# A change to a kernel

A Trainium2 kernel in raw Bass. Each change is traced through the code before it is run; then its result is given, and at the end why.

## The inputs

From the reference program:

~~~python
D_MODEL = 1024
BATCH = 1
SEQ = 512
DEPTH = 1
CHUNK = 64
LEFT_CHUNKS = 8
HEAD_DIM = 64
N_HEADS_A = 8
N_HEADS_B = 8
WIDTH_A = N_HEADS_A * HEAD_DIM
WIDTH_B = N_HEADS_B * HEAD_DIM
MAX_REL = 128
N_REL = 2 * MAX_REL + 1
QUERY_BLOCK = 128
D_FF = 2816
CONV_WIDTH = 3
IN_WIDTH = 3 * WIDTH_A + 3 * WIDTH_B + 2 * D_MODEL
EPS = 1e-6
PLE_DIM = 256
HG_HEADS = 4
HG_DK = 128
HG_DV = 128
HG_KW = HG_HEADS * HG_DK
HG_VW = HG_HEADS * HG_DV
HG_CHUNK = 64
FOX_HEADS = 8
FOX_DH = 64
FOX_W = FOX_HEADS * FOX_DH
FOX_BLOCK = 128
D_FF_2 = ((-(-8 * D_MODEL // 3) + 255) // 256) * 256
OFF_HG_Q = 0
OFF_HG_F = OFF_HG_Q + HG_KW
OFF_HG_I = OFF_HG_F + HG_KW
OFF_HG_G = OFF_HG_I + HG_VW
OFF_FOX_Q = OFF_HG_G + HG_VW
OFF_FOX_K = OFF_FOX_Q + FOX_W
OFF_FOX_V = OFF_FOX_K + FOX_W
OFF_FOX_F = OFF_FOX_V + FOX_W
OFF_GATE = OFF_FOX_F + FOX_HEADS
IN_COLS = OFF_GATE + 2 * D_MODEL
_drawn_inputs = setup_inputs
def setup_inputs(seed=0):
    out = dict(first_inputs(seed))
    for name, value in second_inputs(seed + 1).items():
        if name != "x":
            out[name + "_2"] = value
    return out
def setup_inputs(seed=0):
    import zlib
    import numpy as np
    out = dict(_drawn_inputs(seed))
    spreads = {}
    factors = {'norm1_g': 5.031,
     'q_norm_g': 8.0,
     'k_norm_g': 8.0,
     'rel_bias': 4.553,
     'norm2_g': 3.615,
     'ffn_conv_b': 7.32,
     'norm_mix_g_2': 6.45,
     'hg_lb_logits_2': 8.0,
     'hg_onorm_g_2': 8.0,
     'fox_q_norm_g_2': 21.637,
     'fox_k_norm_g_2': 8.0,
     'norm_ffn_g_2': 18.077,
     'norm_ple_g_2': 64.0,
     'p_2': 2.67,
     'w_ple_gate_2': 3.974,
     'w_ple_proj_2': 2.673}
    for name, (base, spread) in spreads.items():
        noise = np.random.default_rng([zlib.crc32(name.encode()), seed]).standard_normal(out[name].shape)
        drawn = base * np.exp(spread * noise) if base else spread * noise
        out[name] = __import__('jax').numpy.asarray(drawn.astype(out[name].dtype))
    for name, factor in factors.items():
        out[name] = (out[name] * factor).astype(out[name].dtype)
    return out
~~~

## The kernel

This version passes the check below. Parts that the changes do not touch are left out, as marked.

~~~python
import concourse.bass as bass
from concourse import mybir
from contextlib import ExitStack
F32 = mybir.dt.float32
F32R = mybir.dt.float32r
U32 = mybir.dt.uint32
ALU = mybir.AluOpType
ACT = mybir.ActivationFunctionType
AX = mybir.AxisListType
P = 128
S = 512
TB = S // P
D = 1024
DC = D // P
FF = 2816
FC = FF // P
NH = 8
HD = 64
HH = 4
CH = 64
NREL = 257
EPS = 1e-6
NEG = -1e30
SPLIT_SLOTS = 8
RAW_SLOTS = 4
LEVELS = (32, 16, 8, 4, 2, 1)
STEPS = TB * NH
ADDED = 6
LAG = 3
class Phase:
    def __init__(self, name, kc, groups):
        self.name, self.kc, self.groups = name, kc, groups
PHASES = [Phase(*a) for a in (
# ... lines 34 to 39 left out
PH = {}
# ... lines 41 to 46 left out
SLOTS = _slot
OWNER = {name: "adad" for name in ("qB", "kB", "vB", "qA", "kA", "vA", "hi", "fq", "fk", "fv")}
# ... lines 49 to 53 left out
def taken_before(name, g, who):
    total = 0
    for p in PHASES:
        per = OWNER[p.name].count(who)
        if p.name == name:
            return g * per + total if per else total
        total += per * p.groups
    raise KeyError(name)
def previous_group(name, g):
    if g:
        return name, g - 1
    i = PHASES.index(PH[name])
    return (PHASES[i - 1].name, PHASES[i - 1].groups - 1) if i else None
def first_bank(name, g):
    return 4 if (name, g) in (("down1", 0), ("down2", 0), ("pproj", 1)) else 0
def by_tile(name, g):
    return 4 if name in ("out1", "out2", "down1", "down2", "pgate") and g == 1 else 1
def make_schedule():
    s = []
    def run(names, plan=(), fill=True):
        behind = {}
        for at, step in plan:
            behind.setdefault(at, []).append(step)
        n = 0
        for name in names:
            name, _, only = name.partition(":")
            p = PH[name]
            for g in range(p.groups) if not only else [int(only)]:
                for k in range(p.kc):
                    s.append(("slot", name, g, k))
                    if fill and k < p.kc - by_tile(name, g):
                        s.append(("fill", name, g, k))
                    if k == p.kc - 1 and (by_tile(name, g) == 1 or name == "pgate"):
                        s.append(("take", name, g, 0, 4))
                        if fill:
                            s.append(("fill", name, g, k))
                    s.extend(behind.pop(n, ()))
                    n += 1
        assert not behind, behind
    def attention(kind, first, last):
        room = [min(i, STEPS - 1) // NH + 3 for i in range(STEPS + LAG + 3)]
        return [(first + sum(room[:i]) * (last - first + 1) // sum(room), ("att", kind, i))
                for i in range(len(room))]
    def head_norms(q, k, first, first_k):
        tiles = [(at + n, x, n) for x, at in ((q, first), (k, first_k)) for n in range(4)]
        return sorted([(at + 2, ("scale", x, n)) for at, x, n in tiles]
                      + [(at, ("square", x, n)) for at, x, n in tiles], key=lambda x: x[0])
    def residual(name, norm, plan=(), meanwhile=None):
        run([name + ":0"])
        run([name + ":1"], [(1 + j // 2, (what, norm, j)) for j in range(4) for what in ("x_square", "x_add")]
            + list(plan))
        s.extend([("take", name, 1, 0, 1), ("x_square", norm, 4),
                  ("take", name, 1, 1, 2), ("x_square", norm, 5), ("x_add", norm, 4),
                  ("take", name, 1, 2, 3), ("x_square", norm, 6), ("x_add", norm, 5),
                  ("take", name, 1, 3, 4), ("sumsq", norm, 0), ("x_square", norm, 7),
                  ("sumsq", norm, 6), ("sumsq", norm, 7)] + [("warm", norm)] * (meanwhile is None))
        fills = [("fill", name, 1, k) for k in range(PH[name].kc - by_tile(name, 1), PH[name].kc)]
        s.append(("norm", norm, 0))
        if meanwhile:
            run([meanwhile], fill=False)
            name, _, g = meanwhile.partition(":")
            fills += [("fill", name, int(g), k) for k in range(PH[name].kc)]
        s.extend([*fills[:2], ("norm", norm, 1), *fills[2:]])
    s.append(("start",))
    s.extend([("sumsq", 0, 0), ("vec", 0), ("warm", 0), ("norm", 0, 0), ("prefill", 4), ("prefill", 5),
              ("norm", 0, 1), ("prefill", 6), ("prefill", 7)])
    run(["qB", "kB", "vB"], [(16, ("vec", 1))])
    run(["qA", "kA", "vA", "gateB", "branchB", "gateA"],
        attention("B", 0, 23) + head_norms("qA", "kA", 24, 28) + attention("A", 34, 62))
    run(["branchA"])
    residual("out1", 1)
    s.append(("up", "up1"))
    residual("down1", 2, [(4, ("foxw",))])
    levels = []
    for x in range(7):
        levels.append((2 + 3 * x, ("hg_mm", x)))
        if x < 5:
            levels.append((2 + 3 * x, ("hg_prep", x + 1)))
        levels.append((2 + 3 * x, ("hg_merge", x)))
        if x < 5:
            levels.append((2 + 3 * x, ("hg_qk", x + 1)))
    run(["hf", "hq"], [(7, ("hg_decay",)), (15, ("hg_prep", 0)), (15, ("hg_qk", 0))])
    run(["hi", "hg", "fq", "fk", "fv", "gateH", "branchH", "gateF"],
        [(0, ("foxf", 0)), (1, ("foxf", 1)), (5, ("foxf", 2))] + levels
        + [(19 + i, ("hg_scale", i)) for i in range(4)] + [(24, ("hg_kt",))]
        + [(25 + c, ("hg_state", c)) for c in range(7)]
        + [(32 + 2 * p, ("hg_out", p)) for p in range(TB + 1)]
        + head_norms("fq", "fk", 25, 34) + [(42, ("foxc",))]
        + attention("F", 46, 79))
    run(["branchF"])
    residual("out2", 3)
    s.append(("up", "up2"))
    residual("down2", 4, [(4, ("pT",))], "pproj:0")
    run(["pproj:1", "pgate"], [(5 + j, ("xback", j)) for j in range(8)])
    return s
SCHEDULE = make_schedule()
def bank_uses():
    use, count = {}, [0] * 8
    def take(key, bank):
        use[key] = (bank, count[bank])
        count[bank] += 1
    for x in SCHEDULE:
        if x[0] == "start":
            for j in range(4, 8):
                take(("x", j), j)
        elif x[0] in ("vec", "warm"):
            take(x, 5)
        elif x[0] == "sumsq" and x[2] == 0:
            take(("norm", x[1]), 4)
        elif x[0] == "scale":
            take(x, 6)
        elif x[0] == "foxf" and x[1] != 1:
            take(x, 5)
        elif x[0] == "att":
            kind, i = x[1:]
            if i < STEPS:
                take(("sc", kind, i), 4 + i % 2)
            if 0 <= i - LAG < STEPS:
                take(("pt", kind, i - LAG), 6)
            j = i - LAG - 1
            if 0 <= j < STEPS and j % NH == 0:
                take(("out", kind, j // NH), 7)
            j = i - LAG - 2
            if j > 0 and j % NH == 0:
                take(("ot", kind, j // NH - 1), 4 + (i + 1) % 2)
# ... lines 179 to 203 left out
USE = bank_uses()
def square_indices():
    index, n = {}, 0
    for x in SCHEDULE:
        if x[0] == "x_square" and x[2] > 0:
            n += 1
            index[("x_add" if x[2] < ADDED else "sumsq", *x[1:])] = n
        elif x[0] == "square":
            n += 1
            index[("scale", *x[1:])] = n
    return index
SQUARE = square_indices()
CONSUMER = {n: step for step, n in SQUARE.items()}
SUMMED = [step for step in SQUARE if step[0] != "x_add"]
def two_block_kernel(nc, a, out):
    ctx = ExitStack()
    with ctx:
        KB = 1024
# ... lines 222 to 224 left out
        def place(name, shape, dt=F32, offset=None):
            n = 4
            for d in shape[1:]:
                n *= d
            if offset is None:
                offset = at[0]
                at[0] += n + (-n % 64)
            return nc.alloc_sbuf_tensor_at(name, shape, dt, offset=offset)
# ... lines 233 to 245 left out
        vec = place("vec", [P, 53 + 176])
        qk_gain = place("qk_gain", [P, 2])
        lb = place("lb", [P, 6, HH])
# ... lines 249 to 261 left out
        U = at[0]
        assert U + 112 * KB <= nc.sbuf_usable_end, (U, nc.sbuf_usable_end)
        def u(name, kb, shape, dt=F32):
            return place(name, shape, dt, offset=U + kb * KB)
# ... lines 266 to 270 left out
        vrows = u("vrows", 16, [P, 3, P])
# ... lines 272 to 281 left out
        after = [u(f"after{i}", 84 + 2 * i, [P, S]) for i in range(2)]
# ... lines 283 to 296 left out
        state = u("state", 0, [P, NH, S])
# ... lines 298 to 301 left out
        ptok = u("ptok", 100, [P, TB, 256])
        pT_hi = u("pT_hi", 88, [P, 2, S], F32R)
        pT_lo = u("pT_lo", 92, [P, 2, S], F32R)
        pproj = u("pproj", 0, [P, 8, S])
        xback = u("xback", 48, [P, 8, S])
        otok = u("otok", 32, [P, 8, S])
        ps = [ctx.enter_context(nc.psum_tensor(f"bank{i}", [P, S], F32)) for i in range(8)]
        bias_dram = nc.dram_tensor("bias_ext", (NH, 640), F32, kind="Internal").ap()
        c_dram = nc.dram_tensor("c_neg", (NH, S), F32, kind="Internal").ap()
        def sem(name):
            return ctx.enter_context(nc.semaphore(name))
        raw_full = [sem(f"raw_full{i}") for i in range(RAW_SLOTS)]
        hi_full, lo_full = sem("hi_full"), sem("lo_full")
        slot_used = sem("slot_used")
        tile_done = sem("tile_done")
        taken = {"a": sem("taken_act"), "d": sem("taken_dve")}
        act_seq, dve_seq, pool_seq = sem("act_seq"), sem("dve_seq"), sem("pool_seq")
        bank_free = {b: sem(f"bank_free{b}") for b in range(4, 8)}
        const_ready = sem("const_ready")
        const_dve = sem("const_dve")
        x_full = [sem(f"x_full{tb}") for tb in range(TB)]
        gain_full = sem("gain_full")
        vec_full, rb_full, bias_full, small_full = (sem(n) for n in (
            "vec_full", "rb_full", "bias_full", "small_full"))
        vec_done, x_odd, rb_ready, scratch_full = (sem(n) for n in (
            "vec_done", "x_odd", "rb_ready", "scratch_full"))
        xt_done = sem("xt_done")
        x_ready = sem("x_ready")
        sq_ready, sq_used = sem("sq_ready"), sem("sq_used")
        added = sem("added")
        diag_ready, x_sums = sem("diag_ready"), sem("x_sums")
        x_mean, rstd_ready = sem("x_mean"), sem("rstd_ready")
        hf_ready, hhi_ready = sem("hf_ready"), sem("hhi_ready")
        hlo_ready = [sem("hlo_even"), sem("hlo_odd")]
        qkrs_ready = sem("qkrs_ready")
        qk_ready = {n: sem(f"{n}_ready") for n in ("qA", "kA", "fq", "fk")}
        A = {}
        for kind in "BAF":
            A[kind] = {n: sem(f"{n}{kind}") for n in (
                "sc_done", "s_ready", "p_ready", "tr_done", "pv_done", "ot_ready", "ot_done",
                "yhi", "ylo", "keep_ready", "beta_ready", "after_ready")}
        mix_ready, mixhi_ready, mixlo_ready = sem("mix_ready"), sem("mixhi_ready"), sem("mixlo_ready")
        up_sem = {n: {k: sem(f"{n}_{k}") for k in (
            "first", "conv1", "conv2", "silu", "prod", "hi", "lo")} for n in ("up1", "up2")}
        hgs = {n: sem(f"hg_{n}") for n in (
            "lb", "lb_exp", "fg", "k", "log", "b", "diff", "exp", "Q", "K", "lev_done", "merged", "zero",
            "eb", "el", "kt_done", "kt", "u_done", "state", "o_done", "o_sq", "o_ms", "o_rs",
            "o_tok", "ot_done", "y", "yhi", "ylo", "scale", "kd")}
        ff = {n: sem(f"fox_{n}") for n in (
            "w_hi", "w_lo", "mm", "x", "l", "c", "ct", "saved", "rows")}
        p_full, p_done, p_hi, p_lo = (sem(n) for n in ("p_full", "p_done", "p_hi", "p_lo"))
        xback_done, xback_ready = sem("xback_done"), sem("xback_ready")
        out_ready, out_full = sem("out_ready"), sem("out_full")
        def gate(name, j):
            return sig[name][j // 4][:, j % 4, :]
        def of_level(lev, t):
            if lev == 6:
                return t
            m = LEVELS[lev]
            return t.rearrange("p (n w) -> p n w", w=2 * m)[:, :, m:]
        def in_query_order(name, n, bank):
            if name != "qA":
                return qk1[name][:, n, :], bank
            return (qk1[name][:, n, :].rearrange("p (b t) -> p b t", t=P)[:, :, ::-1],
                    bank.rearrange("p (b t) -> p b t", t=P))
        def x_out(e, odd, copy):
            for j in (4 + odd, odd, 2 + odd, 6 + odd):
                e.wait_ge(xt_done, j + 1)
                copy(xT[:, j, :], ps[j][:, :])
                if j >= 4:
                    e.nop().then_inc(bank_free[j], 1)
        def h_rest(e, norm, j):
            e.wait_ge(hhi_ready, norm * DC + j + 1)
            e.tensor_tensor(h_lo[:, j, :], work[j % 2][:, :], h_hi[:, j, :].bitcast(F32), ALU.subtract).then_inc(hlo_ready[j % 2], 1)
        def h_done(e, norm, j):
            e.wait_ge(hlo_ready[j % 2], (norm * DC + j) // 2 + 1)
        def kinds(kind):
            return {"B": ("qB", "kB", "vB", yB), "A": ("qA", "kA", "vA", yA), "F": ("fq", "fk", "fv", yF)}[kind]
        def slots_used(e, name, g, k):
            p = PH[name]
            if k == p.kc - 1:
                e.wait_ge(tile_done, (g + (p.group0 + 1)) * 4)
            else:
                before = p.slot0 - p.group0
                e.wait_ge(slot_used, g * (p.kc - 1) + (before + k + 1))
        def tile_ready(e, name, g, n):
            e.wait_ge(tile_done, g * 4 + (PH[name].group0 * 4 + n + 1))
        def tile_taken(e, name, g, n):
            who = OWNER[name][n]
            e.wait_ge(taken[who], taken_before(name, g, who) + (OWNER[name][:n + 1].count(who)))
        def bank_wait(e, key):
            b, n = USE[key]
            if n:
                e.wait_ge(bank_free[b], n)
            return ps[b]
        def source(name, k, cols):
            r = slice(k * P, (k + 1) * P)
            win = {"qA": 0, "kA": 512, "vA": 1024, "qB": 1536, "kB": 2048, "vB": 2560,
                   "gateA": 3072, "gateB": 4096}
            win2 = {"hq": 0, "hf": 512, "hi": 1024, "hg": 1536, "fq": 2048, "fk": 2560, "fv": 3072,
                    "gateH": 3592, "gateF": 4616}
            rest = {"branchA": "w_branch_a", "branchB": "w_branch_b", "out1": "w_out",
                    "down1": "w_ffn_down", "branchH": "w_branch_a_2", "branchF": "w_branch_b_2",
                    "out2": "w_out_2", "down2": "w_ffn_down_2", "pgate": "w_ple_gate_2",
                    "pproj": "w_ple_proj_2"}
            if name == "up1":
                w = a["w_ffn_up"][0].rearrange("k (t c) -> k t c", t=2)
                return [(slice(0, 512), w[r, :, bass.ds(cols * 256, 256)])]
            if name == "up2":
                return [(slice(0, 256), a["w_ffn_gate_2"][0][r, bass.ds(cols * 256, 256)]),
                        (slice(256, 512), a["w_ffn_up_2"][0][r, bass.ds(cols * 256, 256)])]
            if name in win:
                w, c0 = a["w_in"][0], win[name]
            elif name in win2:
                w, c0 = a["w_in_2"][0], win2[name]
            else:
                w, c0 = a[rest[name]][0], 0
            return [(slice(0, 512), w[r, c0 + cols * 512:c0 + (cols + 1) * 512])]
        block = ctx.enter_context(nc.Block())
        @block.sync
        def _(e):
            for tb in range(TB):
                e.dma_start(xtok[:, tb, :], a["x"][0, tb * P:(tb + 1) * P, :]).then_inc(x_full[tb], 16)
            e.dma_start(vrows[0:8, 0, :], a["norm1_g"].rearrange("a (r c) -> (a r) c", c=P)).then_inc(gain_full, 16)
            def small_loads():
                gains = ("norm1_g", "norm2_g", "norm_mix_g_2", "norm_ffn_g_2", "norm_ple_g_2")
                for i, n in enumerate(gains):
                    if i:
                        yield e.dma_start(vrows[8 * i:8 * i + 8, 0, :], a[n].rearrange("a (r c) -> (a r) c", c=P)).then_inc(vec_full, 16)
                for i, n in enumerate(("q_norm_g", "k_norm_g", "fox_q_norm_g_2", "fox_k_norm_g_2")):
                    yield e.dma_start(vrows[40 + i:41 + i, 0, :].rearrange("a (t c) -> a t c", t=2),
                                a[n][:, None, :].to_broadcast([1, 2, HD])).then_inc(vec_full, 16)
                yield e.dma_start(vrows[44:45, 0, :], a["hg_onorm_g_2"]).then_inc(vec_full, 16)
                yield e.dma_start(vrows[45:53, 0, :], a["hg_lb_logits_2"].rearrange("a (r c) -> (a r) c", c=P)).then_inc(vec_full, 16)
                cw = a["ffn_conv_w"][0].rearrange("t (r c) -> t r c", c=P)
                for t in range(3):
                    row = 44 * (t % 2)
                    yield e.dma_start(vrows[row:row + 44, 1 + t // 2, :], cw[t]).then_inc(vec_full, 16)
                yield e.dma_start(vrows[44:88, 2, :], a["ffn_conv_b"][0].rearrange("(r c) -> r c", c=P)).then_inc(vec_full, 16)
                yield e.dma_start(rb[:, :], a["rel_bias"][0]).then_inc(rb_full, 16)
                yield e.dma_start(fbias[:, :], a["fox_f_bias_2"].rearrange("a h -> h a")).then_inc(small_full, 16)
                with nc.allow_non_contiguous_dma(reason="eight columns of the fused input projection"):
                    yield e.dma_start(wf_raw[:, :, :], a["w_in_2"][0][:, 3584:3592].rearrange("(k p) c -> p k c", p=P)).then_inc(small_full, 16)
            small = small_loads()
            def load(name, g, k, s):
                pos = (PH[name].slot0 + (g * PH[name].kc if isinstance(g, int) else 0) + k)
                if not (isinstance(g, int) and pos < RAW_SLOTS):
                    e.wait_ge(hi_full, s - (RAW_SLOTS - 1))
                    e.wait_ge(lo_full, s - (RAW_SLOTS - 1))
                pos %= RAW_SLOTS
                parts = source(name, k, g)
                for cols, src in parts:
                    dst = w_raw[:, pos, cols]
                    if name == "up1":
                        dst = dst.rearrange("p (t c) -> p t c", t=2)
                    e.dma_start(dst, src).then_inc(raw_full[pos], 32 // len(parts))
            for i, p in enumerate(PHASES):
                if p.name in ("up1", "up2"):
                    with e.Fori(0, p.groups) as g:
                        for k in range(p.kc):
                            load(p.name, g, k, g * p.kc + (p.slot0 + k))
                else:
                    for g in range(p.groups):
                        for k in range(p.kc):
                            load(p.name, g, k, p.slot0 + g * p.kc + k)
# ... lines 467 to 483 left out
        def _(e):
            seq = [0]
            def link(ins):
                seq[0] += 1
                ins.then_inc(pool_seq, 1)
                e.wait_ge(pool_seq, seq[0])
            def lo(pos, s):
                e.wait_ge(hi_full, s + 1)
                e.tensor_tensor(w_lo[:, pos % SPLIT_SLOTS, :], w_raw[:, pos % RAW_SLOTS, :],
                                w_hi[:, pos % SPLIT_SLOTS, :].bitcast(F32), ALU.subtract).then_inc(lo_full, 1)
# ... lines 494 to 515 left out
            for x in SCHEDULE:
# ... lines 517 to 534 left out
                elif x[0] == "att" and x[1] == "B" and 0 <= x[2] - 1 < STEPS:
                    i, n = x[2] - 1, ((x[2] - 1) // NH + 1) * P
                    e.wait_ge(A["B"]["beta_ready"], i + 1)
                    e.wait_ge(A["B"]["after_ready"], i + 1)
                    w = work[i % 4]
                    e.tensor_tensor(w[:, 0:n], w[:, 0:n], after[i % 2][:, 0:n], ALU.mult).then_inc(A["B"]["p_ready"], 1)
                elif x[0] == "hg_decay":
                    e.wait_ge(x_ready, 3 * DC)
                    e.memset(hK[:, :, :], 0.0).then_inc(hgs["zero"], 1)
                elif x[0] == "hg_qk":
                    m = LEVELS[x[1]]
                    k_, e_, o_ = (t[:, :, :].rearrange("p h (n w) -> p (h n) w", w=2 * m)[:, :, 0:m] for t in (hk, hE, hK))
                    e.wait_ge(hgs["zero"], 1)
                    e.wait_ge(hgs["exp"], x[1] + 1)
                    if x[1]:
                        e.wait_ge(hgs["lev_done"], HH * x[1])
                    e.tensor_tensor(o_, k_, e_, ALU.mult).then_inc(hgs["K"], 1)
        def tokens_of(y, kind, qb):
            first = qb * P
            if kind == "A":
                return y[:, :, first + P - 1:(first - 1 if first else None):-1]
            return y[:, :, first:first + P]
        def att_act(e, kind, i):
            a_, ring = A[kind], work[i % 4]
            n = (i // NH + 1) * P
            if i < STEPS and kind == "B":
                e.wait_ge(a_["s_ready"], i + 1)
                if i >= 2:
                    e.wait_ge(a_["after_ready"], i - 1)
                e.activation(keep[i % 2][:, 0:n], ring[:, 0:n], ACT.Sigmoid, scale=-1.0).then_inc(a_["keep_ready"], 1)
                e.activation(ring[:, 0:n], ring[:, 0:n], ACT.Sigmoid).then_inc(a_["beta_ready"], 1)
            elif i < STEPS:
                k = 0 if kind == "A" else 1
                e.wait_ge(a_["s_ready"], i + 1)
                e.activation(ring[:, 0:n], ring[:, 0:n], ACT.Exp, scale=-1.0 if kind == "A" else 1.0,
                             bias=mneg[:, k, i:i + 1], accum_out=rsum[:, k, i:i + 1]).then_inc(a_["p_ready"], 1)
            j = i - LAG - 2
            if j > 0 and j % NH == 0:
                qb = j // NH - 1
                e.wait_ge(a_["ot_done"], qb + 1)
                b, use = USE[("ot", kind, qb)]
                y = kinds(kind)[3]
                e.activation(tokens_of(y[0], kind, qb), ps[b][:, :].rearrange("p (c t) -> p c t", c=4),
                             ACT.Copy).then_inc(a_["yhi"], 1)
        def pt_out(e, kind, j, copy):
            a_ = A[kind]
            n = (j // NH + 1) * P
            e.wait_ge(a_["tr_done"], j + 1)
            if j >= 2:
                e.wait_ge(a_["pv_done"], j - 1)
            b, use = USE[("pt", kind, j)]
            copy(work[4 + j % 2][:, 0:n], ps[b][:, 0:n]).then_inc(bank_free[b], 1)
        def conv_col(tap, tile, half):
            return bass.ds(tile + (53 + 44 * tap + FC * half), 1) if not isinstance(tile, int) else \
                slice(53 + 44 * tap + FC * half + tile, 54 + 44 * tap + FC * half + tile)
        def up_act(e, name, hi):
            p, q = PH[name], up_sem[name]
            def group(g, u_):
# ... lines 593 to 597 left out
                if name == "up1":
                    for n in range(4):
# ... lines 600 to 602 left out
                        e.activation(acc[:, n, :], ps[banks + n][:, :], ACT.Identity,
                                     bias=vec[:, conv_col(3, g * 2 + n % 2, n // 2)],
                                     scale=vec[:, conv_col(2, g * 2 + n % 2, n // 2)]).then_inc(q["first"], 1)
                    for n in range(2):
                        e.wait_ge(taken["d"], taken_before(name, g, "d") + n + 1)
# ... lines 608 to 620 left out
        def up_groups(e, p, group):
            group(0, 0)
            group(1, 1)
            with e.Fori(1, p.groups // 2) as it:
                group(it * 2, 0)
                group(it * 2 + 1, 1)
            group(p.groups - 1, 0)
        @block.scalar
        def _(e):
            seq = [0]
            def link(ins):
                seq[0] += 1
                ins.then_inc(act_seq, 1)
                e.wait_ge(act_seq, seq[0])
            def hi(pos, s, name=None, g=None, k=None):
                r = pos % RAW_SLOTS
                e.wait_ge(raw_full[r], (s - pos) * (32 // RAW_SLOTS) + 32 * (pos // RAW_SLOTS + 1))
                if name:
                    slots_used(e, name, g, k)
                e.activation(w_hi[:, pos % SPLIT_SLOTS, :], w_raw[:, r, :], ACT.Copy).then_inc(hi_full, 1)
            table = [None]
            def uses(name):
                if table[0] != name:
                    e.preload_act_table_set(name + "_and_others")
                table[0] = name
            sq_n = [0]
            def squares_used(n):
                step = CONSUMER[n]
                if step[0] == "x_add":
                    e.wait_ge(added, step[2] + ADDED * (step[1] - 1) + 1)
                else:
                    e.wait_ge(sq_used, SUMMED.index(step) + 1)
            def square(src):
                n = sq_n[0]
                sq_n[0] += 1
                if n >= 2:
                    squares_used(n - 1)
                e.activation(sq_ring[n % 2][:, :], src, ACT.Square).then_inc(sq_ready, 1)
            for x in SCHEDULE:
# ... lines 660 to 683 left out
                elif what == "norm":
                    if x[2] == 0:
# ... lines 686 to 691 left out
                        e.nop().then_inc(bank_free[4], 1)
                        e.activation(work[2][:, :], work[3][:, :], ACT.Exp, scale=-0.5).then_inc(rstd_ready, 1)
                    for j in range(4 * x[2], 4 * x[2] + 4):
                        e.wait_ge(hf_ready, x[1] * DC + j + 1)
                        e.activation(h_hi[:, j, :], work[j % 2][:, :], ACT.Copy).then_inc(hhi_ready, 1)
                elif what == "take":
# ... lines 698 to 702 left out
                    for n in range(first, end):
# ... lines 704 to 707 left out
                        if name in ("qB", "kB", "qA", "kA", "fq", "fk"):
                            o, i_ = in_query_order(name, n, bank)
                            e.activation(o, i_, ACT.Copy, scale=HD ** -0.5 if name == "qB" else 1.0).then_inc(taken["a"], 1)
                        elif name in vtok:
                            e.activation(vtok[name][:, n, :], bank, ACT.Copy).then_inc(taken["a"], 1)
# ... lines 713 to 724 left out
                    if name in ("branchA", "branchF"):
                        for n in range(4):
                            j = 4 * g + n
                            e.wait_ge(mix_ready, (DC if name == "branchF" else 0) + j + 1)
                            e.activation(h_hi[:, j, :], gate("gateA" if name == "branchA" else "gateF", j), ACT.Copy).then_inc(mixhi_ready, 1)
                elif what == "square":
                    tile_taken(e, x[1], 0, x[2])
                    square(qk1[x[1]][:, x[2], :])
                elif what == "scale":
# ... lines 734 to 743 left out
                    e.nop().then_inc(bank_free[b], 1)
                    e.activation(t[:, :], t[:, :], ACT.Exp, scale=-0.5).then_inc(qkrs_ready, 1)
                elif what == "att":
                    uses("sigmoid" if x[1] == "B" else "natural_log_exp")
# ... lines 748 to 829 left out
                    e.tensor_scalar(o, i_, HD ** -0.5 if name == "qB" else 1.0, None,
                                    ALU.mult).then_inc(taken["d"], 1)
# ... lines 832 to 860 left out
                    e.tensor_tensor(h_lo[:, j, :], gate("gateA" if name == "branchA" else "gateF", j),
                                    h_hi[:, j, :].bitcast(F32), ALU.subtract).then_inc(mixlo_ready, 1)
        def att_dve(e, kind, i, link):
# ... lines 864 to 880 left out
            if i < STEPS:
# ... lines 882 to 885 left out
                if kind == "B":
# ... lines 887 to 889 left out
                    e.nop().then_inc(bank_free[b], 1)
                    e.nop().then_inc(a_["s_ready"], 1)
                elif kind == "A":
                    if i == 0:
# ... lines 894 to 898 left out
                    e.nop().then_inc(bank_free[b], 1)
                    e.nop().then_inc(a_["s_ready"], 1)
                else:
                    if i == 0:
# ... lines 903 to 906 left out
                    link(e.tensor_tensor(ring[:, n - P:n], ring[:, n - P:n], causal[:, :], ALU.add))
                    e.tensor_reduce(mneg[:, 1, i:i + 1], ring[:, 0:n], axis=AX.X, op=ALU.max, negate=True).then_inc(a_["s_ready"], 1)
            j = i - LAG - 1
            if 0 <= j < STEPS and j % NH == NH - 1:
                q = j // NH
                e.wait_ge(a_["pv_done"], j + 1)
                if q:
                    e.wait_ge(a_["ot_done"], q)
                b, use = USE[("out", kind, q)]
                o3 = work[6][:, :].rearrange("p (h d) -> p h d", h=NH)
# ... lines 917 to 924 left out
                e.nop().then_inc(bank_free[b], 1)
                e.nop().then_inc(a_["ot_ready"], 1)
            j = i - LAG - 2
            if j > 0 and j % NH == 0:
                q = j // NH - 1
                e.wait_ge(a_["yhi"], q + 1)
                b, use = USE[("ot", kind, q)]
                y = kinds(kind)[3]
                link(e.tensor_tensor(tokens_of(y[1], kind, q), ps[b][:, :].rearrange("p (c t) -> p c t", c=4),
                                     tokens_of(y[0], kind, q).bitcast(F32), ALU.subtract))
                e.nop().then_inc(bank_free[b], 1)
                e.nop().then_inc(a_["ylo"], 1)
        def up_dve(e, name):
            p, q = PH[name], up_sem[name]
# ... lines 939 to 969 left out
        def hg_dve(e, x, link):
            blocks = lambda t, w: t[:, :, :].rearrange("p h (n w) -> p (h n) w", w=w)
            if x[0] == "hg_decay":
                e.wait_ge(hgs["lb_exp"], 1)
                link(e.tensor_tensor(lb[:, 3, :], lb[:, 1, :], lb[:, 2, :], ALU.add))
                link(e.reciprocal(lb[:, 3, :], lb[:, 3, :]))
# ... lines 976 to 981 left out
                link(e.tensor_scalar(hk[:, :, :], hE[:, :, :], -1.0, 1.0, ALU.mult, ALU.add))
                e.nop().then_inc(hgs["fg"], 1)
                e.wait_ge(hgs["log"], 1)
                for h in range(HH):
                    ins = e.tensor_tensor_scan(hb[:, h, :], chunk_start[:, :], hE[:, h, :], 0.0, ALU.mult, ALU.add)
                link(ins)
                link(e.memset(hS[:, :, :], 0.0))
            elif x[0] == "hg_prep":
# ... lines 990 to 996 left out
                link(e.tensor_tensor(e_[:, :, m:], b_[:, :, m:], mid, ALU.subtract))
                e.nop().then_inc(hgs["diff"], 1)
            elif x[0] == "hg_qk":
                lev, m = x[1], LEVELS[x[1]]
                q_, e_, Q_ = (blocks(t, 2 * m) for t in (hq, hE, hQ))
                e.wait_ge(hgs["exp"], lev + 1)
                if lev:
                    e.wait_ge(hgs["lev_done"], HH * lev)
                else:
                    e.wait_ge(hgs["zero"], 1)
                    tile_taken(e, "hq", 0, 3)
                e.tensor_tensor(Q_[:, :, m:], q_[:, :, m:], e_[:, :, m:], ALU.mult).then_inc(hgs["Q"], 1)
            elif x[0] == "hg_merge":
                lev = x[1]
                for h in range(HH):
                    b, use = USE[("lev", lev, h)]
                    e.wait_ge(hgs["lev_done"], HH * lev + h + 1)
                    e.wait_ge(const_ready, 2)
                    mask = of_level(lev, level_mask[:, lev, :].bitcast(U32))[:, None]
# ... lines 1016 to 1018 left out
            elif x[0] == "hg_scale":
                last = lambda t: blocks(t, CH)[:, :, CH - 1:CH]
                if x[1] == 0:
                    e.wait_ge(hgs["lev_done"], HH * 6)
                    e.tensor_tensor(blocks(hK, CH), last(hb).to_broadcast([P, HH * S // CH, CH]), blocks(hb, CH), ALU.subtract).then_inc(hgs["kd"], 1)
                elif x[1] == 1:
                    e.wait_ge(hgs["eb"], 1)
                    e.tensor_tensor(hQ[:, :, :], hq[:, :, :], hE[:, :, :], ALU.mult).then_inc(hgs["scale"], 1)
                elif x[1] == 2:
                    e.tensor_copy(decay[:, :, :].rearrange("p h c -> p (h c)")[:, :, None], last(hE)).then_inc(hgs["scale"], 1)
                else:
                    e.wait_ge(hgs["el"], 1)
                    e.tensor_tensor(hK[:, :, :], hK[:, :, :], hk[:, :, :], ALU.mult).then_inc(hgs["scale"], 1)
            elif x[0] == "hg_state":
                c = x[1]
                b, use = USE[("st", c)]
                e.wait_ge(hgs["u_done"], c + 1)
                if c == 0:
                    link(e.tensor_copy(state[:, 1, :], ps[b][:, :]))
# ... lines 1038 to 1043 left out
                e.nop().then_inc(bank_free[b], 1)
                e.nop().then_inc(hgs["state"], 1)
            elif x[0] == "hg_out":
                if x[1] < TB:
                    pr = x[1]
                    b, use = USE[("ho", pr)]
                    e.wait_ge(hgs["o_sq"], pr + 1)
                    e.tensor_reduce(hstat[:, pr, 0, :], work[0][:, :].rearrange("p (h v) -> p h v", h=HH), axis=AX.X, op=ALU.add).then_inc(hgs["o_ms"], 1)
                    e.wait_ge(hgs["o_rs"], pr + 1)
                    if pr:
                        e.wait_ge(hgs["ot_done"], pr)
                    link(e.tensor_tensor(work[1][:, :].rearrange("p (h v) -> p h v", h=HH), ps[b][:, :].rearrange("p (h v) -> p h v", h=HH),
                                         hstat[:, pr, 2, :][:, :, None].to_broadcast([P, HH, P]), ALU.mult))
                    e.nop().then_inc(bank_free[b], 1)
                    e.nop().then_inc(hgs["o_tok"], 1)
                if x[1] > 0:
                    pr = x[1] - 1
                    b, use = USE[("hot", pr)]
                    e.wait_ge(hgs["ot_done"], pr + 1)
                    tile_taken(e, "hg", 0, 3)
                    c = slice(pr * P, (pr + 1) * P)
# ... lines 1065 to 1068 left out
                    e.nop().then_inc(hgs["y"], 1)
                    e.wait_ge(hgs["yhi"], pr + 1)
                    e.tensor_tensor(yH[1][:, :, c], w3, yH[0][:, :, c].bitcast(F32), ALU.subtract).then_inc(hgs["ylo"], 1)
        @block.vector
        def _(e):
            seq = [0]
            def link(ins):
                seq[0] += 1
                ins.then_inc(dve_seq, 1)
                e.wait_ge(dve_seq, seq[0])
            for x in SCHEDULE:
# ... lines 1080 to 1096 left out
                elif what == "vec":
# ... lines 1098 to 1112 left out
                    e.tensor_tensor(lb[:, 1, :], vec[:, 45:49], lb[:, 0, :], ALU.subtract)
                    e.tensor_tensor(lb[:, 2, :], vec[:, 49:53], lb[:, 0, :], ALU.subtract).then_inc(hgs["lb"], 1)
                elif what == "norm":
                    if x[2] == 0:
                        e.wait_ge(rstd_ready, x[1] + 1)
                    gain = 8 * x[1]
                    def scaled(j):
                        if j >= 2:
                            h_done(e, x[1], j - 2)
                        e.scalar_tensor_tensor(out=work[j % 2][:, :], in0=xT[:, j, :], scalar=vec[:, gain + j:gain + j + 1],
                                               in1=work[2][:, :], op0=ALU.mult, op1=ALU.mult).then_inc(hf_ready, 1)
# ... lines 1124 to 1176 left out
                    e.nop().then_inc(p_lo, 1)
                elif what == "xback":
                    j = x[1]
                    b, use = USE[x]
                    e.wait_ge(xback_done, j + 1)
                    link(e.tensor_copy(xback[:, j, :], ps[b][:, :]))
                    e.nop().then_inc(bank_free[b], 1)
                    e.nop().then_inc(xback_ready, 1)
        def att_pe(e, kind, i):
            a_ = A[kind]
            qn, kn, vn, _ = kinds(kind)
            j = i - LAG - 1
            if 0 <= j < STEPS:
                qb, h = divmod(j, NH)
                if h == 0:
                    bank_wait(e, ("out", kind, qb))
                if j == 0:
                    tile_taken(e, vn, 0, 2)
                    tile_taken(e, vn, 0, 3)
                b, use = USE[("pt", kind, j)]
                e.wait_ge(bank_free[b], use + 1)
                for c in range(qb + 1):
                    mm = e.matmul(ps[7][:, h * HD:(h + 1) * HD], work[4 + j % 2][:, c * P:(c + 1) * P],
                                  vtok[vn][:, c, h * HD:(h + 1) * HD], start=c == 0, stop=c == qb)
                mm.then_inc(a_["pv_done"], 1)
            j = i - LAG
            if 0 <= j < STEPS:
                bank = bank_wait(e, ("pt", kind, j))
                e.wait_ge(a_["p_ready"], j + 1)
                for c in range(j // NH + 1):
                    mm = e.transpose(bank[:, c * P:(c + 1) * P], work[j % 4][:, c * P:(c + 1) * P], ident[:, :])
                mm.then_inc(a_["tr_done"], 1)
            if i < STEPS:
                qb, h = divmod(i, NH)
                if i == 0:
                    if kind == "B":
                        for nm in (qn, kn, vn):
                            tile_taken(e, nm, 0, 2)
                            tile_taken(e, nm, 0, 3)
                    else:
                        e.wait_ge(qk_ready[qn], 4)
                        e.wait_ge(qk_ready[kn], 4)
                r = slice(64 * (h % 2), 64 * (h % 2) + 64)
                n = (qb + 1) * P
                bank = bank_wait(e, ("sc", kind, i))
                e.matmul(bank[:, 0:n], qk1[qn][r, h // 2, qb * P:n], qk1[kn][r, h // 2, 0:n], start=True, stop=True).then_inc(a_["sc_done"], 1)
            j = i - LAG - 2
            if j > 0 and j % NH == 0:
                q = j // NH - 1
                bank = bank_wait(e, ("ot", kind, q))
                e.wait_ge(a_["ot_ready"], q + 1)
                for c in range(4):
                    mm = e.transpose(bank[:, c * P:(c + 1) * P], work[6][:, c * P:(c + 1) * P], ident[:, :])
                mm.then_inc(a_["ot_done"], 1)
        @block.tensor
        def _(e):
            def operand(name, k):
                if name.startswith("branch"):
                    y = {"B": yB, "A": yA, "H": yH, "F": yF}[name[-1]]
                    return y[0][:, k, :], y[1][:, k, :]
                if name.startswith("down"):
                    return g_hi[:, k, :], g_lo[:, k, :]
                if name == "pproj":
                    return pT_hi[:, k, :], pT_lo[:, k, :]
                return h_hi[:, k, :], h_lo[:, k, :]
            norm_of = {"qB": 0, "kB": 0, "vB": 0, "qA": 0, "kA": 0, "vA": 0, "gateB": 0, "gateA": 0,
                       "up1": 1, "hq": 2, "hf": 2, "hi": 2, "hg": 2, "fq": 2, "fk": 2, "fv": 2,
                       "gateH": 2, "gateF": 2, "up2": 3, "pgate": 4}
            def activations_ready(name, g, k):
                first = isinstance(g, int) and g == 0
                if not first:
                    return
                if name in norm_of and name in ("qB", "up1", "hf", "up2", "pgate"):
# ... lines 1250 to 1254 left out
                elif name.startswith("branch") and k == 0:
                    if name == "branchH":
                        e.wait_ge(hgs["ylo"], TB)
                    else:
                        e.wait_ge(A[name[-1]]["ylo"], TB)
                elif name == "pproj" and k == 0:
                    e.wait_ge(p_lo, 1)
            def tile_products(name, g, k, banks, n):
                p = PH[name]
                pos = (p.slot0 + (g * p.kc if isinstance(g, int) else 0) + k) % SPLIT_SLOTS
                x_hi, x_lo = operand(name, k)
                c = slice(n * P, (n + 1) * P)
                if name in ("vB", "vA", "fv", "hi", "pproj", "pgate"):
                    ops = [(x_hi[:, c], w_lo[:, pos, :]), (x_lo[:, c], w_hi[:, pos, :]), (x_hi[:, c], w_hi[:, pos, :])]
                else:
                    ops = [(w_lo[:, pos, c], x_hi), (w_hi[:, pos, c], x_lo), (w_hi[:, pos, c], x_hi)]
                for i, (l, r) in enumerate(ops):
                    mm = e.matmul(ps[banks + n][:, :], l, r, start=k == 0 and i == 0, stop=k == p.kc - 1 and i == 2)
                return mm
# ... lines 1274 to 1291 left out
            for x in SCHEDULE:
# ... lines 1293 to 1307 left out
                elif what == "vec":
                    bank = bank_wait(e, x)
                    e.wait_ge(*((gain_full, 16), (vec_full, 16 * 14))[x[1]])
                    for i, n, c in (((0, 8, 0),), ((0, 53, 0), (1, 88, 53), (2, 88, 141)))[x[1]]:
                        mm = e.transpose(bank[:, c:c + n], vrows[0:n, i, :], ident[0:n, 0:n])
# ... lines 1313 to 1344 left out
                    def group(g, u_):
                        def check(n):
                            if isinstance(g, int) and g == 0:
                                tile_taken(e, *previous_group(name, 0), n)
                            elif isinstance(g, int) and g == 1:
                                b, use = USE[(name, 4 + n)]
                                e.wait_ge(bank_free[b], use)
                            else:
                                tile_taken(e, name, g - 2, n)
                        for k in range(p.kc):
                            slot(name, g, k, 4 * u_, check)
# ... lines 1356 to 1375 left out
                elif what == "hg_mm":
# ... lines 1377 to 1381 left out
                    for h in range(HH):
                        bank = bank_wait(e, ("lev", lev, h))
                        for pr in range(TB):
                            c = slice(pr * P, (pr + 1) * P)
                            mm = e.matmul(of_level(lev, bank[:, c]), k_[:, h, c], of_level(lev, q_[:, h, c]), start=True, stop=True)
                        mm.then_inc(hgs["lev_done"], 1)
                elif what == "hg_kt":
                    e.wait_ge(hgs["scale"], 3)
                    for h in range(HH):
                        bank = bank_wait(e, ("kt", h))
                        for pr in range(TB):
                            c = slice(pr * P, (pr + 1) * P)
                            mm = e.transpose(bank[:, c], hK[:, h, c], ident[:, :])
                        mm.then_inc(hgs["kt_done"], 1)
                elif what == "hg_state":
                    c = x[1]
# ... lines 1398 to 1405 left out
                    for h in range(HH):
                        mm = e.matmul(bank[:, h * P:(h + 1) * P], hKt[r, h, pr * P:(pr + 1) * P], hv[r, pr, h * P:(h + 1) * P],
                                      start=True, stop=True)
                    mm.then_inc(hgs["u_done"], 1)
                elif what == "hg_out":
                    if x[1] < TB:
                        pr = x[1]
                        bank = bank_wait(e, ("ho", pr))
                        e.wait_ge(hgs["state"], min(2 * pr + 1, 7))
                        for h in range(HH):
                            v = slice(h * P, (h + 1) * P)
                            e.matmul(bank[:, v], hS[:, h, pr * P:(pr + 1) * P], hv[:, pr, v], start=True, stop=False, skip_group_check=True)
                            for half in range(2):
                                c = 2 * pr + half
                                if c:
                                    mm = e.matmul(bank[64 * half:64 * half + 64, v], hQ[:, h, c * CH:(c + 1) * CH], state[:, c, v],
                                                  start=False, stop=True, skip_group_check=True)
                        mm.then_inc(hgs["o_done"], 1)
                    if x[1] > 0:
                        pr = x[1] - 1
                        bank = bank_wait(e, ("hot", pr))
                        e.wait_ge(hgs["o_tok"], pr + 1)
                        for h in range(HH):
                            mm = e.transpose(bank[:, h * P:(h + 1) * P], work[1][:, h * P:(h + 1) * P], ident[:, :])
                        mm.then_inc(hgs["ot_done"], 1)
                elif what == "pT":
                    e.wait_ge(p_full, 16)
# ... lines 1433 to 1443 left out
_INS = ['x', 'norm1_g', 'w_in', 'q_norm_g', 'k_norm_g', 'rel_bias', 'w_branch_a', 'w_branch_b', 'w_out',
# ... lines 1445 to 1448 left out
def kernel(**inputs):
# ... lines 1450 to 1454 left out
    for name in _INS:
        v = np.ascontiguousarray(inputs[name])
        arrays[f"in_{name}"] = v
        aps[name] = nc.dram_tensor(f"in_{name}", v.shape, mybir.dt.from_np(v.dtype), kind="ExternalInput").ap()
    out = nc.dram_tensor("out_x", (1, S, D), F32, kind="ExternalOutput").ap()
# ... lines 1460 to 1463 left out
~~~

## The check

Each version is built for the chip and then run in the instruction-level simulator with its race detector on. The run must end, and the outputs must be finite and agree with the reference within bounds. A version can fail by a data race, a semaphore race, a deadlock, NaN or inf, wrong values, a read of memory that it has not written, or a refusal by the build. The simulator fills memory that was never written with NaN and refuses most reads of bytes that still belong to an earlier tile.

## Change 1, to the kernel above

~~~diff
--- before.py
+++ after.py
@@ -117,9 +117,8 @@
     s.append(("start",))
     s.extend([("sumsq", 0, 0), ("vec", 0), ("warm", 0), ("norm", 0, 0), ("prefill", 4), ("prefill", 5),
               ("norm", 0, 1), ("prefill", 6), ("prefill", 7)])
-    run(["qB", "kB", "vB"], [(16, ("vec", 1))])
-    run(["qA", "kA", "vA", "gateB", "branchB", "gateA"],
-        attention("B", 0, 23) + head_norms("qA", "kA", 24, 28) + attention("A", 34, 62))
+    run(["qB", "kB", "vB", "qA", "kA", "vA", "gateB", "branchB", "gateA"],
+        [(16, ("vec", 1))] + attention("B", 22, 48) + head_norms("qA", "kA", 49, 53) + attention("A", 59, 85))
     run(["branchA"])
     residual("out1", 1)
     s.append(("up", "up1"))
@@ -137,9 +136,9 @@
         [(0, ("foxf", 0)), (1, ("foxf", 1)), (5, ("foxf", 2))] + levels
         + [(19 + i, ("hg_scale", i)) for i in range(4)] + [(24, ("hg_kt",))]
         + [(25 + c, ("hg_state", c)) for c in range(7)]
-        + [(32 + 2 * p, ("hg_out", p)) for p in range(TB + 1)]
+        + [(33 + 2 * p, ("hg_out", p)) for p in range(TB + 1)]
         + head_norms("fq", "fk", 25, 34) + [(42, ("foxc",))]
-        + attention("F", 46, 79))
+        + attention("F", 48, 79))
     run(["branchF"])
     residual("out2", 3)
     s.append(("up", "up2"))
@@ -335,18 +334,17 @@
         hlo_ready = [sem("hlo_even"), sem("hlo_odd")]
         qkrs_ready = sem("qkrs_ready")
         qk_ready = {n: sem(f"{n}_ready") for n in ("qA", "kA", "fq", "fk")}
-        A = {}
-        for kind in "BAF":
-            A[kind] = {n: sem(f"{n}{kind}") for n in (
-                "sc_done", "s_ready", "p_ready", "tr_done", "pv_done", "ot_ready", "ot_done",
-                "yhi", "ylo", "keep_ready", "beta_ready", "after_ready")}
+        A = {kind: {n: sem(f"{n}{kind}") for n in (
+            "sc_done", "s_ready", "p_ready", "tr_done", "pv_done", "ot_ready", "ot_done", "yhi", "ylo")}
+            for kind in "BAF"}
+        A["B"] |= {n: sem(f"{n}B") for n in ("keep_ready", "beta_ready", "after_ready")}
         mix_ready, mixhi_ready, mixlo_ready = sem("mix_ready"), sem("mixhi_ready"), sem("mixlo_ready")
         up_sem = {n: {k: sem(f"{n}_{k}") for k in (
             "first", "conv1", "conv2", "silu", "prod", "hi", "lo")} for n in ("up1", "up2")}
         hgs = {n: sem(f"hg_{n}") for n in (
-            "lb", "lb_exp", "fg", "k", "log", "b", "diff", "exp", "Q", "K", "lev_done", "merged", "zero",
-            "eb", "el", "kt_done", "kt", "u_done", "state", "o_done", "o_sq", "o_ms", "o_rs",
-            "o_tok", "ot_done", "y", "yhi", "ylo", "scale", "kd")}
+            "lb", "lb_exp", "fg", "log", "diff", "exp", "Q", "K", "lev_done", "zero", "eb",
+            "el", "kt_done", "u_done", "state", "o_done", "o_sq", "o_ms", "o_rs", "o_tok",
+            "ot_done", "y", "yhi", "ylo", "scale", "kd")}
         ff = {n: sem(f"fox_{n}") for n in (
             "w_hi", "w_lo", "mm", "x", "l", "c", "ct", "saved", "rows")}
         p_full, p_done, p_hi, p_lo = (sem(n) for n in ("p_full", "p_done", "p_hi", "p_lo"))
@@ -424,10 +422,9 @@
                 e.dma_start(xtok[:, tb, :], a["x"][0, tb * P:(tb + 1) * P, :]).then_inc(x_full[tb], 16)
             e.dma_start(vrows[0:8, 0, :], a["norm1_g"].rearrange("a (r c) -> (a r) c", c=P)).then_inc(gain_full, 16)
             def small_loads():
-                gains = ("norm1_g", "norm2_g", "norm_mix_g_2", "norm_ffn_g_2", "norm_ple_g_2")
-                for i, n in enumerate(gains):
-                    if i:
-                        yield e.dma_start(vrows[8 * i:8 * i + 8, 0, :], a[n].rearrange("a (r c) -> (a r) c", c=P)).then_inc(vec_full, 16)
+                gains = ("norm2_g", "norm_mix_g_2", "norm_ffn_g_2", "norm_ple_g_2")
+                for i, n in enumerate(gains, 1):
+                    yield e.dma_start(vrows[8 * i:8 * i + 8, 0, :], a[n].rearrange("a (r c) -> (a r) c", c=P)).then_inc(vec_full, 16)
                 for i, n in enumerate(("q_norm_g", "k_norm_g", "fox_q_norm_g_2", "fox_k_norm_g_2")):
                     yield e.dma_start(vrows[40 + i:41 + i, 0, :].rearrange("a (t c) -> a t c", t=2),
                                 a[n][:, None, :].to_broadcast([1, 2, HD])).then_inc(vec_full, 16)
@@ -1210,7 +1207,7 @@
                 qb, h = divmod(i, NH)
                 if i == 0:
                     if kind == "B":
-                        for nm in (qn, kn, vn):
+                        for nm in (qn, kn):
                             tile_taken(e, nm, 0, 2)
                             tile_taken(e, nm, 0, 3)
                     else:
~~~

### Trace

1. The diff in order.
- `run(...)`: the two first runs become one. `vec 1` stays at position 16. Attention B goes to 22..48, head norms to 49/53, attention A to 59..85.
- Second block: `hg_out` moves from 32+2p to 33+2p, attention F from 46 to 48.
- `A[kind]`: `keep_ready`, `beta_ready`, `after_ready` exist only for B.
- `hgs`: the keys `k`, `b`, `merged`, `kt` go.
- `small_loads`: `norm1_g` leaves the tuple, `enumerate(gains, 1)`.
- `att_pe`: at i == 0 of kind B, the waits on `vn` go.

2. Positions in the merged run. qB is 0..7, kB 8..15, vB 16..23, qA 24..31, kA 32..39, vA 40..47, assuming eight k-steps and one group each (D/P = 8, width 512). In those units the old B range 0..23 was 24..47, the old head norms were 48 and 52, the old A range was 58..86. So attention B starts two positions earlier, inside vB.

3. Attention B by hand. `STEPS` = 32, `LAG` = 3, and `room` has 38 entries: eight 3s, eight 4s, eight 5s, fourteen 6s, sum 180. The span is 27, so position is 22 + sum(room[:i])*27//180.
- i = 0, 1, 2: sums 0, 3, 6 give 22, 22, 22.
- i = 3, 4: sums 9, 12 give 23, 23.
- i = 5: sum 15 gives 24.
- i = 16: sum 56 gives 30.
- i = 37: sum 174 gives 48.

4. Can value data be read before it is written? V is read in `vtok[vn][:, c, ...]` under j = i - LAG - 1, so first at i = 4, position 23. In `run`, the order at position 23 is `slot`, then `take`, then `fill`, then `s.extend(behind.pop(n, ()))`. The take of vB therefore stands before att 3 and att 4 for ACT and DVE. On PE the guard is `if j == 0: tile_taken(e, vn, 0, 2); tile_taken(e, vn, 0, 3)`, which remains. OWNER "adad" makes tile 2 the second of ACT and tile 3 the second of DVE; the counted waits need both increments of each engine, so all four tiles are covered. The PSUM page says ScalarE and VectorE queues are strict FIFO, and `then_inc` fires on completion. The removed wait was redundant for V.

5. Did the removed wait also hold a deadlock or a needed order? Had it stayed, PE at att 0 (position 22) would wait for a take of vB whose products come at position 23 on the same PE: a hang. The removal is what makes the move possible. What att 0 reads is `qk1[qB]` and `qk1[kB]`, and the loop `for nm in (qn, kn)` keeps those waits. Their takes stand at 7 and 15.

6. Does any engine in att 0..2 wait for something issued after slot vB 7? PE att 0..2 has no transpose (i - LAG < 0) and no V product. ACT att 2 waits `after_ready` 1; Pool att 1 waits `beta_ready` 1 and `after_ready` 1; p_ready 1 feeds PE at att 3. The producers stand in att steps no later than the consumer's, as far as printed; the front of `att_dve` is left out. The take of vB now falls between att 2 and att 3. A take waits only for PE's vB products, which follow PE att 2. PE att 2 needs bank 4 free from att 0, done by DVE in att 0, before the take. No cycle appears.

7. Are banks shared between vB and early attention? vB has `first_bank` 0, so banks 0..3. Scores go to 4 + i % 2, probabilities to 6, output to 7. `vec 1` uses bank 5 at position 16; `bank_uses` walks the new SCHEDULE, so ("sc","B",1) takes its count after it and `bank_wait` orders them. Distinct banks for vB and attention, counted uses within a bank.

8. Are the `work` buffers still in use by norm 0 when DVE first writes work[0]? `h_rest` reads work[j % 2]. DVE's write follows score data from PE, whose queue has already run the qB products that need `h_lo`. The chain through PE closes it.

9. Tail of block one. Head norms: qA squares 49..52, scales 51..54; kA squares 53..56, scales 55..58. Attention B's last step is 48, before the first square; attention A's first is 59, after the last scale. `qk_ready` 4 is met. `SQUARE` is rebuilt from the same schedule. gateB 48..63, branchB 64..71 (WIDTH 512, four k-steps, two groups), gateA 72..87. branchB at 64 waits `A["B"]["ylo"]` 4, last produced by att 37 at 48. A ends at 59 + 174*27//180 = 85, below 88, so `assert not behind` holds.

10. Block two. hi 0..7, hg 8..15, fq 16..23, fk 24..31, fv 32..39, gateH 40..55, branchH 56..63, gateF 64..79. `hg_out` falls at 33, 35, 37, 39, 41; the last `hg_state` is at 31, `foxc` at 42, so order among them is kept. branchH at 56 waits `hgs["ylo"]` TB, given by hg_out 4 at 41. Attention F begins at 48, after fk's last scale at 39 and after hg_out 4, so work[0] and work[1] are free through DVE's waits for `o_rs` and `ot_done`. Its last is 48 + 174*32//180 = 78 < 80.

11. One order flips: `hg_out 3` was at 38, before the take of fv at 39; now it stands after that take at 39. Does `vtok["fv"]` lie over `hS`, `hQ`, `hv` or `state`, which hg_out 3 still reads? The placements are left out (only `state` at 0 KB is printed). The printed lines give no overlap, so this stays a residual risk, not a finding. Squares and scales of fk at 34..39 already interleaved with hg_out; bank order is again counted by `USE`.

12. Names. The printed uses of `hgs` are lb, lb_exp, fg, log, zero, diff, exp, Q, K, lev_done, scale, kd, eb, el, kt_done, u_done, state, o_done, o_sq, o_ms, o_rs, o_tok, ot_done, y, yhi, ylo: all still listed. `k`, `b`, `merged`, `kt` appear in no printed line, though parts of `hg_dve` and the ACT and PE branches are left out. `keep_ready`, `beta_ready` and `after_ready` are touched in print only under kind B. `|=` on a dict is plain Python.

13. `small_loads`. The old loop skipped i = 0; the new one numbers 1..4 with rows 8..39 the same. Count: 4 + 4 + 1 + 1 + 3 + 1 = 14, and PE waits `16 * 14`. It matches, and `norm1_g` is still loaded under `gain_full`.

14. Weighing. No fault follows from the printed lines. The riskiest new access is the V read in attention B, closed by the `j == 0` waits and by the take standing before att 4. The remaining doubt is unseen placement of fv beside hg_out 3, and a hidden use of a removed key. The forecast is that the version passes.

Verdict before the run: it passes the check (chance of passing: 79 in 100).

### Result

The version passed the check.

## Why change 1 passed

A near version deadlocked:

~~~text
DeadlockException: Deadlock detected!
simulate(): machine quiescent with 10 timeline(s) still parked — deadlock:
  Core 0: DVE waits for PE, PE waits for ACT, ACT waits for DVE.
  The program has branches, so an instruction said to be still to come may never run.
  Core 0: DVE is stuck at I-5157 (TensorTensor, kernel.py:888): sc_doneB (Sem150) is 0 and must be >= 1. PE I-8175 (Matmult, kernel.py:1221) would add 1, but comes 1 instruction after I-8174, where PE is stuck; 31 more instructions would add to it.
[cut]
~~~

From that version to this one (the hunks that bear on the fault; 3 others are left out):

~~~diff
--- before.py
+++ after.py
@@ -119,5 +119,5 @@
               ("norm", 0, 1), ("prefill", 6), ("prefill", 7)])
     run(["qB", "kB", "vB", "qA", "kA", "vA", "gateB", "branchB", "gateA"],
-        [(16, ("vec", 1))] + attention("B", 22, 47) + head_norms("qA", "kA", 48, 52) + attention("A", 58, 86))
+        [(16, ("vec", 1))] + attention("B", 22, 48) + head_norms("qA", "kA", 49, 53) + attention("A", 59, 85))
     run(["branchA"])
     residual("out1", 1)
@@ -1210,5 +1208,5 @@
                 if i == 0:
                     if kind == "B":
-                        for nm in (qn, kn, vn):
+                        for nm in (qn, kn):
                             tile_taken(e, nm, 0, 2)
                             tile_taken(e, nm, 0, 3)
~~~

The place most likely to break is the start of attention B. The merged run puts att 0, 1 and 2 at position 22, while vB fills 16..23 and its take stands at 23. The version passes because the only takes that PE at att 0 waits for are those of what the score matmuls read: `for nm in (qn, kn)`. The values are still guarded at their first read, under `if j == 0:`, by `tile_taken(e, vn, 0, 2)` and `tile_taken(e, vn, 0, 3)`. That is att 4, at position 23, which is emitted after the take.

The near version also began at 22 but kept `(qn, kn, vn)`. Its message shows DVE at I-5157 needing `sc_doneB` >= 1, and PE stuck at I-8174, one instruction before the first score matmul. PE's wait on ACT is likely the count for vB tile 2. ACT reaches that take only after att 0..2, where it waits for `s_ready` from DVE, and DVE waits for the scores. Even without attention on ACT, the last vB products come later in PE's own queue.

The rule comes from the code and the message: an in-order engine may not wait for a result that needs instructions behind that wait. The original kernel kept the same wait safely, because attention B began after the whole vB run.

On a chip. No chip run of this version is shown, and a pass in the simulator leaves that open.

The trace in hindsight. The forecast was right. Step 5 decided it: it predicted the hang of the retained `vn` wait, and step 4 showed that the later wait still covers V. One false statement, in step 11: "One order flips". More do: `hg_out 1` stood before fk's square 0 at 34 and now follows it, at 35. `hg_out 2` moves from before to after fk's square 2 and scale 0 at 36, and `hg_out 3` likewise passes scale 2 at 38. The other recounted numbers hold. Steps 6, 8, 11 and 12 lean on left-out lines. The pass settles, for the simulator, the overlap of fv with `hg_out 3` and any use of the removed semaphore keys.

To carry over. When a schedule change starts a consumer before a producer phase has ended, check each wait at its new place for producers later in the same engine's queue, and confirm that a wait dropped there still stands before the first real read.
